# One step of a two-layer hybrid attention, recurrence and gated-FFN block

A Trainium2 kernel in Tile, and a series of changes to it. Each change is traced through the code, then its result is given.

The kernel keeps the residual stream `X` in SBUF as 8 feature chunks by 384 tokens and runs, for each of two layers, an `ffn`, a `mixer` and a second `ffn`. The operands of the `ffn` products and of the projections printed in `mixer` are split into a high and a low part, and each such product is issued as three matmuls by `mm3`, which accumulate in one PSUM bank. Between blocks, `Residual` gathers sums and squares with small matmuls, and `next_input` normalises `X`, applies the modulation vectors and splits the result into `hh` and `hl`. The modulation vectors in `modv` come from a `Pump` that streams `w_mod` in numbered steps spread over the other work, each group of steps ending in a write by `finish`. Tile orders engines by the accesses to each tile, and the pools limit how many tiles of one tag are live at once.

## The inputs

The reference program's inputs, by name, type and shape:

~~~text
x_prompt: float32 [1, 128, 1024]
x_sample: float32 [1, 256, 1024]
cache_ckv: float32 [1, 2, 128, 256]
cache_krope: float32 [1, 2, 128, 32]
state_lru: float32 [1, 2, 2, 512]
c: float32 [1, 1024]
c_ctx: float32 [1024]
w_mod: float32 [2, 1024, 9216]
b_mod: float32 [2, 9216]
ln_g: float32 [2, 3, 1024]
ln_b: float32 [2, 3, 1024]
w_ffn_up: float32 [2, 2, 1024, 5632]
w_ffn_down: float32 [2, 2, 2816, 1024]
w_in: float32 [2, 1024, 1696]
q_norm_g: float32 [2, 384]
kv_norm_g: float32 [2, 256]
w_uq: float32 [2, 384, 768]
w_ukv: float32 [2, 256, 1024]
conv_w: float32 [2, 4, 512]
conv_b: float32 [2, 512]
lru_w_a: float32 [2, 2, 8, 64, 64]
lru_b_a: float32 [2, 2, 512]
lru_w_x: float32 [2, 2, 8, 64, 64]
lru_b_x: float32 [2, 2, 512]
lru_lambda: float32 [2, 2, 512]
w_o: float32 [2, 1024, 1024]
~~~

## The kernel

This version passes the check below. Parts that the changes do not touch are left out, as marked.

~~~python
import math
from contextlib import ExitStack
import concourse.bass as bass
import concourse.tile as tile
from concourse import mybir
from concourse.masks import make_identity
from concourse._compat import with_exitstack
F32 = mybir.dt.float32
F32R = mybir.dt.float32r
AF = mybir.ActivationFunctionType
ALU = mybir.AluOpType
AX = mybir.AxisListType
PSUM = bass.MemoryType.PSUM
P = 128
D = 1024
KD = D // P
NC_TOK = 128
NL_TOK = 256
T = NC_TOK + NL_TOK
PAST = 128
DEPTH = 2
GRID_W = 64
H = 8
DN = 64
DR = 32
DV = 64
KV = 256
QL = 384
LW = 512
NLC = LW // P
LBD = 64
LRU_C = 8.0
CONV_W = 4
DFF = 2816
NF = DFF // P
O_CQ, O_KV, O_KR, O_UX, O_UG = 0, 384, 640, 672, 1184
N_MOD = 9
WM_AHEAD = 3
PIECE_AHEAD = 100
CHAIN_AHEAD = 200
ALPHA = (2.0 * DEPTH) ** 0.25
ATTN_SCALE = 1.0 / math.sqrt(DN + DR)
LN_EPS = 1e-5
RMS_EPS = 1e-6
ROPE_BASE = 10000.0
GELU_C = math.sqrt(2.0 / math.pi)
COND = ((0, NC_TOK), (NC_TOK, T))
HALF = KD // 2
def by_vector(*mods):
    return [([x], c, c + HALF, True) for x in mods for c in (0, HALF)]
def by_tensor(*mods):
    return [(list(mods), 0, KD, False)]
PUMPED = (by_vector((0, 2), (0, 3), (0, 4)) + by_tensor((0, 5)) + by_tensor((0, 6), (0, 7)) + by_tensor((0, 8), (1, 0))
          + by_vector((1, 1), (1, 3), (1, 4)) + by_tensor((1, 2)) + by_tensor((1, 5), (1, 6)) + by_tensor((1, 7))
          + by_tensor((1, 8)))
UP = [f for f in range(3, 21) if f % 3]
PLAN = ((UP, ()), (UP, ()), ((), ()), ((), ()))
NEXT_STEPS = (3, 3, 4, 3, 3)
MIX_STEPS = (14, 10)
@with_exitstack
def hybrid_step_kernel(ctx: ExitStack, tc: tile.TileContext, A):
    nc = tc.nc
    const = ctx.enter_context(tc.tile_pool(name="const", bufs=1))
    act = ctx.enter_context(tc.tile_pool(name="act", bufs=1))
    stage = ctx.enter_context(tc.tile_pool(name="stage", bufs=3))
    split_pool = ctx.enter_context(tc.tile_pool(name="split", bufs=3))
    wmp = ctx.enter_context(tc.tile_pool(name="wmp", bufs=3))
    tmp = ctx.enter_context(tc.tile_pool(name="tmp", bufs=2))
    ps_a = ctx.enter_context(tc.tile_pool(name="ps_a", bufs=4, space=PSUM))
    ps_g = ctx.enter_context(tc.tile_pool(name="ps_g", bufs=1, space=PSUM))
    ps_m = ctx.enter_context(tc.tile_pool(name="ps_m", bufs=3, space=PSUM))
    n_ps = [0]
    def acc_tile():
        n_ps[0] += 1
        return ps_a.tile([P, 512], F32, tag="acc", name=f"acc{n_ps[0]}")
    def misc_tile():
        n_ps[0] += 1
        return ps_m.tile([P, 512], F32, tag="ms", name=f"ms{n_ps[0]}")
    ident = const.tile([P, P], F32, name="ident")
    make_identity(nc, ident)
    ones32 = const.tile([P, 32], F32, name="ones32")
    nc.vector.memset(ones32, 1.0)
    mean_w = const.tile([P, P], F32, name="mean_w")
    nc.vector.memset(mean_w, 1.0 / D)
    zeros = const.tile([P, 6], F32, name="zeros")
    nc.vector.memset(zeros, 0.0)
    mhalf = const.tile([P, 4], F32, name="mhalf")
    nc.vector.memset(mhalf, -0.5)
    def selector(name, entries, n):
        t = const.tile([P, n], F32, name=name)
        nc.vector.memset(t, 0.0)
        for row, col, v in entries:
            nc.vector.memset(t[row : row + 1, col : col + 1], v)
        return t
# ... lines 95 to 113 left out
    def load_small(gi):
        rows = sum(ap.shape[0] for _, ap in groups[gi])
        nat = tmp.tile([P, P], F32, tag="nat", name=f"nat{gi}")
        r = 0
        for _, ap in groups[gi]:
            nc.sync.dma_start(nat[r : r + ap.shape[0], :], ap)
            r += ap.shape[0]
        ps = misc_tile()
        nc.tensor.transpose(ps[:, :rows], nat[:rows, :], ident[:rows, :rows])
        t = const.tile([P, rows], F32, name=f"small{gi}")
        nc.vector.tensor_copy(t, ps[:, :rows])
        r = 0
        for n, ap in groups[gi]:
            vec[n] = t[:, r : r + ap.shape[0]]
            r += ap.shape[0]
    load_small(0)
    sil = const.tile([P, KD, 32], F32, name="sil")
# ... lines 131 to 133 left out
    rows = const.tile([P, 2, 32], F32, name="rows")
# ... lines 135 to 137 left out
    modv = [const.tile([P, N_MOD, KD, 2], F32, name=f"modv{l}") for l in range(DEPTH)]
    class Pump:
        def __init__(self, groups):
            self.steps = []
            for gi, (mods, c0, c1, vector) in enumerate(groups):
                nk = 2 * KD // (len(mods) * (c1 - c0))
                self.steps += [(gi, mods, c0, c1, k, nk, vector) for k in range(0, KD, nk)]
            self.tiles, self.loaded, self.done, self.ready = {}, 0, 0, None
        def load(self, ahead):
            while self.loaded < min(len(self.steps), self.done + ahead):
                gi, mods, c0, c1, k, nk, _ = self.steps[self.loaded]
                wm = wmp.tile([P, 2 * D], F32, tag="wm", name=f"wm{gi}_{k}")
                w = (c1 - c0) * P
                joined = len(mods) > 1 and w == D and all(x == (mods[0][0], mods[0][1] + i) for i, x in enumerate(mods))
                parts = [(mods[0], len(mods) * w)] if joined else [(x, w) for x in mods]
                o = 0
                for (l, m), n in parts:
                    src = A["w_mod"][l, k * P : (k + nk) * P, m * D + c0 * P : m * D + c0 * P + n]
                    nc.sync.dma_start(wm[:, o : o + nk * n].rearrange("p (k c) -> p k c", k=nk),
                                      src.rearrange("(k p) c -> p k c", p=P))
                    o += nk * n
                self.tiles[self.loaded] = wm
                self.loaded += 1
        def step(self, n=1):
            for _ in range(n):
                self.finish()
                self.load(1)
                gi, mods, c0, c1, k0, nk, vector = self.steps[self.done]
                wm = self.tiles.pop(self.done)
                nm, ncc = len(mods), c1 - c0
                w = nm * ncc * P
                if k0 == 0:
                    self.ps, self.fresh, self.sum = ps_g.tile([P, 512], F32, tag="gm", name=f"gm{gi}"), True, None
                if vector:
                    self.add_vector(gi, wm[:, : nk * w].rearrange("p (k c) -> p k c", k=nk), k0)
                else:
                    wv = wm[:, : nk * w].rearrange("p (m k c) -> p k m c", m=nm, k=nk)
                    for kk in range(nk):
                        self.add_tensor(sil[:, k0 + kk, :], wv[:, kk].rearrange("p m (x g i) -> p g m x i", g=4, i=32),
                                        self.sum is None and k0 + kk == KD - 1)
                self.done += 1
                if k0 + nk == KD:
                    self.ready = (gi, mods, c0, c1)
                    if not vector:
                        self.finish()
        def finish(self):
            if self.ready is None:
                return
            gi, mods, c0, c1 = self.ready
            nm, ncc, self.ready = len(mods), c1 - c0, None
            if self.sum is not None:
                for r in range(2):
                    self.add_tensor(rows[:, r], self.sum[:, r].rearrange("p (m x g i) -> p g m x i", m=nm, g=4, i=32), r == 1)
            for i, (l, m) in enumerate(mods):
                tt = tmp.tile([P, ncc, 32], F32, tag="gmt", name=f"gmt{gi}{i}", bufs=1)
                nc.vector.transpose(tt.rearrange("p a b -> p (a b)"), self.ps[:, i * ncc * 32 : (i + 1) * ncc * 32])
                nc.vector.tensor_tensor(
                    modv[l][:, m, c0:c1], tt[:, :, 0:2],
                    vec[f"b_mod{l}"][:, m * KD + c0 : m * KD + c1].unsqueeze(2).to_broadcast([P, ncc, 2]), op=ALU.add)
        def add_tensor(self, lhsT, wv, stop):
            n = wv.shape[2] * wv.shape[3] * 32
            for g in range(4):
                nc.tensor.matmul(self.ps[32 * g : 32 * g + 32, :n], lhsT, wv[:, g], start=self.fresh, stop=stop)
            self.fresh = False
        def add_vector(self, gi, wv, k0):
            first = self.sum is None
            if first:
                self.sum = tmp.tile([P, 2, wv.shape[2]], F32, tag="gsum", name=f"gsum{gi}", bufs=1)
            for kk in range(wv.shape[1]):
                for r in range(2):
                    s = sil[:, k0 + kk, r : r + 1]
                    if first and kk == 0:
                        nc.vector.tensor_scalar_mul(self.sum[:, r], wv[:, kk], s)
                    else:
                        nc.vector.scalar_tensor_tensor(self.sum[:, r], wv[:, kk], s, self.sum[:, r], op0=ALU.mult, op1=ALU.add)
    pump = Pump([([(0, 0), (0, 1)], c, c + HALF, False) for c in (0, HALF)] + PUMPED)
    X = act.tile([P, KD, T], F32, name="X")
    def h_tiles(name):
        hh = act.tile([P, KD, T], F32R, tag="hh", name=f"hh_{name}")
        hl = act.tile([P, KD, T], F32R, tag="hl", name=f"hl_{name}")
        return hh, hl
    def load_x(pool):
        xn = []
        for i in range(T // P):
            xn.append(pool.tile([P, D], F32, name=f"xn{i}"))
            nc.sync.dma_start(xn[i], A["x_prompt"][0] if i == 0 else A["x_sample"][0, (i - 1) * P : i * P])
        for c in range(KD):
            ps = acc_tile()
            for i in range(T // P):
                nc.tensor.transpose(ps[:, i * P : (i + 1) * P], xn[i][:, c * P : (c + 1) * P], ident)
            nc.scalar.mul(X[:, c, :], ps[:, :T], ALPHA)
    def split_affine(hh, hl, c, G, B, swift=False):
        h32 = tmp.tile([P, T], F32, tag="t1", bufs=3, name=f"h32_{n_ps[0]}_{c}")
        for r, (t0, t1) in enumerate(COND):
            if swift and r == 0:
                nc.vector.tensor_scalar(hh[:, c, t0:t1], X[:, c, t0:t1], G[:, c, r : r + 1], B[:, c, r : r + 1],
                                        op0=ALU.mult, op1=ALU.add)
            else:
                nc.scalar.activation(hh[:, c, t0:t1], X[:, c, t0:t1], AF.Identity,
                                     bias=B[:, c, r : r + 1], scale=G[:, c, r : r + 1])
            if c % 2:
                nc.scalar.activation(h32[:, t0:t1], X[:, c, t0:t1], AF.Identity,
                                     bias=B[:, c, r : r + 1], scale=G[:, c, r : r + 1])
            else:
                nc.vector.tensor_scalar(h32[:, t0:t1], X[:, c, t0:t1], G[:, c, r : r + 1], B[:, c, r : r + 1],
                                        op0=ALU.mult, op1=ALU.add)
        nc.vector.tensor_tensor(hl[:, c, :], h32, hh[:, c, :].bitcast(F32), op=ALU.subtract)
    n_w = [0]
    def load_w(parts, turn=None):
        n_w[0] += 1
        ws = stage.tile([P, 2048], F32, tag="ws", name=f"ws{n_w[0]}")
        for view, src in parts:
            nc.sync.dma_start(view(ws), src)
        if turn is not None:
            turn(ws)
        return ws
    def load_rows(w, r0, nk, c0, ncol):
        def view(t):
            return t[:, : nk * ncol].rearrange("p (k c) -> p k c", c=ncol)
        return view(load_w([(view, w[r0 : r0 + nk * P, c0 : c0 + ncol].rearrange("(k p) c -> p k c", p=P))]))
    def piece(src):
        n_w[0] += 1
        _, a, b = src.shape
        parts = []
        for tag in ("wh", "wl"):
            t = split_pool.tile([P, 1024], F32R, tag=tag, name=f"{tag}{n_w[0]}")
            parts.append(t[:, : a * b].rearrange("p (a b) -> p a b", b=b))
        with tc.high_priority(offset=PIECE_AHEAD):
            nc.scalar.copy(parts[0], src)
            nc.vector.tensor_tensor(parts[1], src, parts[0].bitcast(F32), op=ALU.subtract)
        return parts
    newest = {}
    def mm3(ps, wh, wl, xh, xl, start, stop):
        nc.tensor.matmul(ps, wh, xh, start=start, stop=False)
        nc.tensor.matmul(ps, wh, xl, start=False, stop=False)
        newest["product"] = nc.tensor.matmul(ps, wl, xh, start=False, stop=stop)
    def fill(ins, n=1):
        with tc.high_priority(offset=CHAIN_AHEAD), tc.issue_after(ins.ins):
            pump.step(n)
    def product(ps, w, col, hh, hl, nk=KD):
        wh, wl = piece(w[:, :, col : col + P])
        for k in range(nk):
            mm3(ps, wh[:, k], wl[:, k], hh[:, k, :], hl[:, k, :], k == 0, k == nk - 1)
    def rstd_columns(ps, n, eps, name):
        v = tmp.tile([P, 4], F32, tag="v4", name=f"v_{name}")
        nc.vector.tensor_scalar(v[:, :n], ps, 1.0, eps, op0=ALU.mult, op1=ALU.add)
        r = tmp.tile([P, 4], F32, tag="r4", name=f"r_{name}")
        nc.gpsimd.tensor_tensor(r[:, :n], v[:, :n], mhalf[:, :n], op=ALU.pow)
        return r
    class Residual:
        broadcast = True
        def __init__(self, name, gate):
            self.name, self.gate = name, gate
            self.sums = [tmp.tile([P, T], F32, tag=f"sum{i}", name=f"sum{i}_{name}", bufs=1) for i in range(2)]
        def add(self, c, ps):
            last = c == KD - 1
            with tc.high_priority(offset=CHAIN_AHEAD) if last else ExitStack():
                for r, (t0, t1) in enumerate(COND):
                    nc.vector.scalar_tensor_tensor(X[:, c, t0:t1], ps[:, t0:t1], self.gate[:, c, r : r + 1], X[:, c, t0:t1],
                                                   op0=ALU.mult, op1=ALU.add)
                sq = self.sums[1]
                if c > 0:
                    sq = tmp.tile([P, T], F32, tag="sq", name=f"sq_{self.name}_{c}", bufs=3)
                nc.scalar.activation(sq, X[:, c, :], AF.Square)
            if c == 0:
                return
            if not last:
                nc.gpsimd.tensor_tensor(self.sums[0], X[:, 0, :] if c == 1 else self.sums[0], X[:, c, :], op=ALU.add)
                nc.gpsimd.tensor_tensor(self.sums[1], self.sums[1], sq, op=ALU.add)
                if c == KD - 2:
                    self.pt = [misc_tile() for _ in range(2)]
                    for j in range(2):
                        nc.tensor.matmul(self.pt[j][:, :3], mean_w, zeros[:, :3], start=True, stop=False)
                        self.columns(j, self.sums[j])
                    if self.broadcast:
                        self.pm = misc_tile()
                        nc.tensor.matmul(self.pm[:, :T], mean_w, self.sums[0], start=True, stop=False)
            else:
                self.tail = (X[:, c, :], sq)
        def columns(self, j, src, stop=False):
            for i in range(T // P):
                last = nc.tensor.matmul(self.pt[j][:, i : i + 1], src[:, i * P : (i + 1) * P], mean_w[:, 0:1],
                                        start=False, stop=stop and i == T // P - 1)
            return last
        def moments(self, fills=0):
            name = self.name
            if fills:
                fill(newest["product"])
            with tc.high_priority(offset=CHAIN_AHEAD):
                self.columns(0, self.tail[0], stop=True)
                if self.broadcast:
                    nc.tensor.matmul(self.pm[:, :T], mean_w, self.tail[0], start=False, stop=True)
                mean = tmp.tile([P, 4], F32, tag="v4", name=f"mean_{name}")
                nc.vector.tensor_copy(mean[:, :3], self.pt[0][:, :3])
                m2 = tmp.tile([P, 4], F32, tag="m2", name=f"m2_{name}")
                nc.vector.tensor_tensor(m2[:, :3], mean[:, :3], mean[:, :3], op=ALU.mult)
                last = self.columns(1, self.tail[1], stop=True)
                nc.vector.scalar_tensor_tensor(m2[:, :3], self.pt[1][:, :3], LN_EPS, m2[:, :3], op0=ALU.add, op1=ALU.subtract)
                rs = tmp.tile([P, 4], F32, tag="r4", name=f"r_{name}")
                nc.gpsimd.tensor_tensor(rs[:, :3], m2[:, :3], mhalf[:, :3], op=ALU.pow)
            if fills > 1:
                fill(last)
            return mean, rs
        def normalise(self, fills):
            _, rs = self.moments(fills)
            pm, pr = self.pm, misc_tile()
            with tc.high_priority(offset=CHAIN_AHEAD):
                for i in range(3):
                    last = nc.tensor.matmul(pr[:, i * P : (i + 1) * P], rs[:, i : i + 1].to_broadcast([P, P]), ident,
                                            start=True, stop=True)
            if fills > 2:
                fill(last, fills - 2)
            for c in range(KD):
                nc.vector.tensor_tensor(X[:, c, :], X[:, c, :], pm[:, :T], op=ALU.subtract)
                nc.vector.tensor_tensor(X[:, c, :], X[:, c, :], pr[:, :T], op=ALU.mult)
                yield c
    class LastResidual(Residual):
        broadcast = False
        def __init__(self, name, gate):
            super().__init__(name, gate)
            t = [wmp.tile([P, 2 * D], F32, tag="wm", name=f"last{i}") for i in range(3)]
            self.rows = [t[0][:, :D], t[0][:, D:], t[1][:, :D]]
            self.g, self.b = t[2][:, :D], t[2][:, D:]
            l = DEPTH - 1
            nc.sync.dma_start(self.g, A["ln_g"][l, 2].partition_broadcast(P))
            nc.sync.dma_start(self.b, A["ln_b"][l, 2].partition_broadcast(P))
        def add(self, c, ps):
            super().add(c, ps)
            pt = misc_tile()
            for i in range(3):
                nc.tensor.transpose(pt[:, i * P : (i + 1) * P], X[:, c, i * P : (i + 1) * P], ident)
            for i in range(3):
                (nc.vector.tensor_copy if i == 2 else nc.scalar.copy)(self.rows[i][:, c * P : (c + 1) * P], pt[:, i * P : (i + 1) * P])
        def finish(self, dsts):
            mean, rs = self.moments()
            for i, dst in enumerate(dsts):
                r = self.rows[i]
                for h in range(2):
                    s = slice(h * D // 2, (h + 1) * D // 2)
                    nc.vector.scalar_tensor_tensor(r[:, s], r[:, s], mean[:, i : i + 1], self.g[:, s], op0=ALU.subtract, op1=ALU.mult)
                    nc.vector.scalar_tensor_tensor(r[:, s], r[:, s], rs[:, i : i + 1], self.b[:, s], op0=ALU.mult, op1=ALU.add)
                    nc.sync.dma_start(dst[:, s], r[:, s])
    def boundary_vectors(l, s, nl, nm):
        g = vec["ln_g"][:, (3 * l + s) * KD : (3 * l + s + 1) * KD]
        b = vec["ln_b"][:, (3 * l + s) * KD : (3 * l + s + 1) * KD]
        gb, bb = (x.unsqueeze(2).to_broadcast([P, KD, 2]) for x in (g, b))
        G = tmp.tile([P, KD, 2], F32, tag="G", name=f"G{l}{s}")
        B = tmp.tile([P, KD, 2], F32, tag="B", name=f"B{l}{s}")
        ag = tmp.tile([P, 2, KD], F32, tag="ag", name=f"ag{l}{s}")
        nc.vector.scalar_tensor_tensor(G, modv[nl][:, nm + 1], 1.0, gb, op0=ALU.add, op1=ALU.mult)
        nc.vector.scalar_tensor_tensor(B, modv[nl][:, nm + 1], 1.0, bb, op0=ALU.add, op1=ALU.mult)
        nc.vector.tensor_tensor(B, B, modv[nl][:, nm], op=ALU.add)
        nc.vector.tensor_scalar_mul(ag[:, 0], g, ALPHA)
        nc.vector.tensor_scalar_mul(ag[:, 1], b, ALPHA)
        return G, B, ag
    def next_input(res, l, s, nl, nm, steps):
        pump.finish()
        G, B, ag = boundary_vectors(l, s, nl, nm)
        hh, hl = h_tiles(f"{nl}{nm}")
        for c in res.normalise(steps):
            split_affine(hh, hl, c, G, B, swift=c == 0)
        for c in range(KD):
            nc.gpsimd.tensor_scalar(X[:, c, :], X[:, c, :], ag[:, 0, c : c + 1], ag[:, 1, c : c + 1],
                                    op0=ALU.mult, op1=ALU.add)
        return hh, hl
    def ffn(l, s, hh, hl, up_steps, down_steps, first=None, residual=Residual):
        wu, wd = A["w_ffn_up"][l, s], A["w_ffn_down"][l, s]
        with tc.tile_pool(name=f"ffn{l}{s}", bufs=1) as fp:
            gh = fp.tile([P, NF, T], F32R, name=f"gh{l}{s}")
            gl = fp.tile([P, NF, T], F32R, name=f"gl{l}{s}")
            for j in range(NF // 2):
                if j == 0 and first is not None:
                    wg, wx = first
                else:
                    wg, wx = (load_rows(wu, 0, KD, o + 2 * P * j, 2 * P) for o in (0, DFF))
                for i in range(2):
                    f = 2 * j + i
                    pg, px = acc_tile(), acc_tile()
                    product(pg[:, :T], wg, i * P, hh, hl)
                    product(px[:, :T], wx, i * P, hh, hl)
                    a = tmp.tile([P, T], F32, tag="t1", bufs=3, name=f"a{l}{s}_{f}")
                    nc.scalar.activation(a, pg[:, :T], AF.Silu)
                    nc.vector.tensor_tensor(a, a, px[:, :T], op=ALU.mult)
                    nc.scalar.copy(gh[:, f, :], a)
                    nc.vector.tensor_tensor(gl[:, f, :], a, gh[:, f, :].bitcast(F32), op=ALU.subtract)
                    if f - 2 in up_steps:
                        pump.finish()
                    if f in up_steps:
                        pump.load(WM_AHEAD)
                        pump.step()
            m = 2 if s == 0 else 8
            pump.finish()
            gate = tmp.tile([P, KD, 2], F32, tag="gate", name=f"gate{l}{s}")
            nc.vector.tensor_scalar_mul(gate, modv[l][:, m], 0.5)
            res = residual(f"f{l}{s}", gate)
            for j in range(KD // 2):
                pp = [acc_tile(), acc_tile()]
                for f0, nf in ((0, 8), (8, 8), (16, 6)):
                    w = load_rows(wd, f0 * P, nf, 2 * P * j, 2 * P)
                    if 3 * j + f0 // 8 in down_steps:
                        pump.load(WM_AHEAD)
                        pump.step()
                    for i in range(2):
                        wh, wl = piece(w[:, :, i * P : (i + 1) * P])
                        for f in range(nf):
                            mm3(pp[i][:, :T], wh[:, f], wl[:, f],
                                gh[:, f0 + f, :], gl[:, f0 + f, :], f0 + f == 0, f0 + f == NF - 1)
                for i in range(2):
                    res.add(2 * j + i, pp[i])
        return res
    def token_scale(sq_chunks, sel, eps, name):
        st = misc_tile()
        n = len(sq_chunks)
        for g, sq in enumerate(sq_chunks):
            nc.tensor.matmul(st[32 * g : 32 * g + 32, :T], ones32, sq, start=True, stop=True)
        sb = tmp.tile([P, T], F32, tag="sum0", name=f"st_{name}", bufs=1)
        nc.vector.tensor_copy(sb[: 32 * n], st[: 32 * n, :T])
        pt = misc_tile()
        for i in range(3):
            nc.tensor.matmul(pt[:, i : i + 1], sb[: 32 * n, i * P : (i + 1) * P], sel[: 32 * n], start=True, stop=True)
        rs = rstd_columns(pt[:, :3], 3, eps, name)
        pr = misc_tile()
        for i in range(3):
            nc.tensor.matmul(pr[:, i * P : (i + 1) * P], rs[:, i : i + 1].to_broadcast([P, P]), ident, start=True, stop=True)
        return pr
    def mixer(l, hh, hl, steps):
        w_in = A["w_in"][l]
        with ExitStack() as es:
            def pool(name, **kw):
                return tc.tile_pool(name=f"{name}{l}", bufs=1, reuse_waits="tile", **kw)
            mp = es.enter_context(pool("mix"))
            kr = mp.tile([P, 512], F32, name=f"kr{l}")
            rr = mp.tile([P, T], F32, name=f"rr{l}")
            ckh = mp.tile([P, 2, 512], F32R, name=f"ckh{l}")
            ckl = mp.tile([P, 2, 512], F32R, name=f"ckl{l}")
            cqh = mp.tile([P, 3, T], F32R, name=f"cqh{l}")
            cql = mp.tile([P, 3, T], F32R, name=f"cql{l}")
            us = [mp.tile([P, T], F32, name=f"uc{l}{c}") for c in range(NLC)]
# ... lines 476 to 478 left out
            ckv = lp.tile([P, 2, 512], F32, name=f"ckv{l}")
# ... lines 480 to 487 left out
            nat = tmp.tile([P, KV], F32, tag="sq", bufs=3, name=f"cn{l}")
            nc.sync.dma_start(nat, A["cache_ckv"][0, l])
            natr = tmp.tile([P, DR], F32, tag="sq", bufs=3, name=f"crn{l}")
# ... lines 491 to 499 left out
            for j in range(2):
# ... lines 501 to 504 left out
                sq = tmp.tile([P, T], F32, tag="sq", name=f"sqkv{l}{j}", bufs=3)
# ... lines 506 to 520 left out
            ob = tmp.tile([P, KV], F32, tag="sq", name=f"ob{l}", bufs=3)
            nc.scalar.copy(ob, ps[:, :KV])
            nc.sync.dma_start(A["o_ckv"][0, l], ob)
            def turn(ws):
                v = ws[:, : KD * P].rearrange("p (k c) -> p k c", c=P)
                nc.gpsimd.tensor_copy(v[:, :, 96:112], v[:, :, 80:96])
                nc.gpsimd.tensor_copy(v[:, :, 112:128], v[:, :, 64:80])
# ... lines 528 to 532 left out
            krm = tmp.tile([P, T], F32, tag="t1", bufs=3, name=f"krm{l}")
# ... lines 534 to 540 left out
            ob = tmp.tile([P, DR], F32, tag="obr", name=f"obr{l}", bufs=1)
# ... lines 542 to 545 left out
            for j in range(3):
# ... lines 547 to 551 left out
                sq = tmp.tile([P, T], F32, tag="sq", name=f"sqq{l}{j}", bufs=3)
                nc.scalar.activation(sq, ps[:, :T], AF.Square)
                sqs.append(sq)
                h32 = tmp.tile([P, T], F32, tag="t1", bufs=3, name=f"cq32{l}{j}")
# ... lines 556 to 562 left out
            def gate_branch(c):
                if c % 2 == 0:
                    w_g[0] = load_rows(w_in, 0, KD, O_UG + c * P, 2 * P)
                ps = acc_tile()
                product(ps[:, :T], w_g[0], (c % 2) * P, hh, hl)
                s2 = tmp.tile([P, T], F32, tag="t1", bufs=3, name=f"gu{l}{c}")
                nc.scalar.activation(s2, ps[:, :T], AF.Square, scale=math.sqrt(0.044715))
                nc.vector.scalar_tensor_tensor(s2, s2, 1.0, ps[:, :T], op0=ALU.add, op1=ALU.mult)
                nc.scalar.activation(s2, s2, AF.Tanh, scale=GELU_C)
                nc.vector.scalar_tensor_tensor(s2, s2, 1.0, ps[:, :T], op0=ALU.add, op1=ALU.mult)
                nc.vector.scalar_tensor_tensor(us[c], us[c], 0.5, s2, op0=ALU.mult, op1=ALU.mult)
# ... lines 574 to 577 left out
            vt = qkv.tile([P, 4, H * DV], F32, name=f"vt{l}")
# ... lines 579 to 585 left out
            w_uq = A["w_uq"][l].rearrange("(k p) (h e) -> p k h e", p=P, h=H)
            def turn_q(ws):
                v = ws[:, :1536].rearrange("p (x e) -> p x e", e=P)
                nc.gpsimd.tensor_copy(v[:, :, 96:112], v[:, :, 80:96])
                nc.gpsimd.tensor_copy(v[:, :, 112:128], v[:, :, 64:80])
            def keys(hf):
                kT[hf] = qkv.tile([P, 4, 512], F32, tag="kT", name=f"kT{l}{hf}")
                wh, wl = piece(w_kv[:, :, 0, 256 * hf : 256 * hf + 256])
                for j in range(2):
                    ps = acc_tile()
                    for k in range(2):
                        mm3(ps, wh[:, k, j * P : (j + 1) * P], wl[:, k, j * P : (j + 1) * P], ckh[:, k, :], ckl[:, k, :], k == 0, k == 1)
                    nc.vector.tensor_copy(kT[hf][0:64, 2 * j, :], ps[0:64])
                    nc.scalar.copy(kT[hf][0:64, 2 * j + 1, :], ps[64:128])
                for h in range(4):
                    nc.sync.dma_start(kT[hf][64:96, h, :], kr[64:96, :])
            def values():
                wh, wl = piece(w_kv[:, :, 1, :])
                for t in range(4):
                    ps = acc_tile()
                    for k in range(2):
                        mm3(ps, ckh[:, k, t * P : (t + 1) * P], ckl[:, k, t * P : (t + 1) * P], wh[:, k], wl[:, k], k == 0, k == 1)
                    (nc.scalar.copy if t % 2 else nc.vector.tensor_copy)(vt[:, t, :], ps)
            def queries(hf):
                qT[hf] = qkv.tile([P, 4, T], F32, tag="qT", name=f"qT{l}{hf}")
# ... lines 611 to 613 left out
                for j in range(4):
# ... lines 615 to 620 left out
                    t2 = tmp.tile([P, T], F32, tag="t1", bufs=3, name=f"qr2{l}{hf}{j}")
# ... lines 622 to 638 left out
            for hp in range(H // 2):
# ... lines 640 to 643 left out
                ops = ps_m.tile([P, 512], F32, tag="ms", name=f"pv{l}{hp}")
                pTs = []
                for e in range(2):
# ... lines 647 to 650 left out
                    mx = tmp.tile([P, 4], F32, tag="mx", name=f"mx{l}{h}")
# ... lines 652 to 655 left out
                    pr_ = sp.tile([P, 896], F32, tag="p", name=f"p{l}{h}", bufs=2)
                    sm = tmp.tile([P, 4], F32, tag="sm", name=f"sm{l}{h}")
# ... lines 658 to 664 left out
                    pT = sp.tile([P, 896], F32, tag="pT", name=f"pT{l}{h}", bufs=2)
# ... lines 666 to 701 left out
    def conv(l, c, u, ps):
        def wk(k):
            i = (l * CONV_W + k) * NLC + c
            return vec["conv_w"][:, i : i + 1]
        nc.scalar.activation(u, ps[:, :T], AF.Identity, bias=vec["conv_b"][:, l * NLC + c : l * NLC + c + 1], scale=wk(2))
        for k in (0, 1, 3):
            s = k - 2
            for t0, t1 in COND:
                o0, o1 = max(t0, t0 - s), min(t1, t1 - s)
                nc.vector.scalar_tensor_tensor(u[:, o0:o1], ps[:, o0 + s : o1 + s], wk(k), u[:, o0:o1],
                                               op0=ALU.mult, op1=ALU.add)
    def load_gates(l):
# ... lines 714 to 721 left out
        ws = stage.tile([P, 2048], F32, tag="ws", name=f"wsg{l}")
# ... lines 723 to 726 left out
    def lru_steps(l, lp, gw, us):
        st = {}
        def gates(c):
            uh = lp.tile([P, T], F32R, tag="uch", name=f"uch{l}{c}")
            ul = lp.tile([P, T], F32R, tag="ucl", name=f"ucl{l}{c}")
# ... lines 732 to 734 left out
            tr, ti = (lp.tile([P, 2, T], F32, tag=n, name=f"{n}{l}{c}", bufs=2) for n in ("tr", "ti"))
# ... lines 736 to 742 left out
        def decay(c):
            tr, ti = st[c]
            av, s = (lp.tile([P, 2, T], F32, tag=n, name=f"{n}{l}{c}", bufs=b) for n, b in (("av", 1), ("s", 1)))
            for d in range(2):
                ix = (l * 2 + d) * NLC + c
                k = half_l[:, ix : ix + 1]
                nc.scalar.activation(av[:, d], tr[:, d], AF.Exp, bias=k, scale=k)
                nc.scalar.activation(tr[:, d], tr[:, d], AF.Tanh, bias=k, scale=k)
                nc.vector.scalar_tensor_tensor(ti[:, d], ti[:, d], 1.0, us[c], op0=ALU.add, op1=ALU.mult)
            nc.scalar.activation(s, av, AF.Square)
            nc.vector.scalar_tensor_tensor(tr, s, 1.0, tr, op0=ALU.add, op1=ALU.mult)
            st[c].append(av)
        def scan(c):
            tr, ti, av = st[c]
            nc.vector.tensor_tensor(ti, tr, ti, op=ALU.mult)
            for d in range(2):
                ix = (l * 2 + d) * NLC + c
                for t0, t1, init in ((0, P, 0.0), (P, T, vec["state"][:, ix : ix + 1])):
                    sl = slice(t0, t1) if d == 0 else slice(t1 - 1, t0 - 1 if t0 else None, -1)
                    nc.vector.tensor_tensor_scan(tr[:, d, sl], av[:, d, sl], ti[:, d, sl], init, op0=ALU.mult, op1=ALU.add)
                e = P - 1 if d == 0 else 0
                nc.scalar.copy(stf[:, ix : ix + 1], tr[:, d, e : e + 1])
            nc.vector.tensor_tensor(us[c], tr[:, 0], tr[:, 1], op=ALU.add)
        for c in range(0, NLC, 2):
# ... lines 767 to 773 left out
            for i in (c, c + 1):
                nc.scalar.activation(st[i][0], st[i][0], AF.Sqrt, scale=-0.25)
            scan(c)
            yield
# ... lines 778 to 781 left out
    G0 = const.tile([P, KD, 2], F32, name="G0")
    hh, hl = h_tiles("in")
    with tc.tile_pool(name="init", bufs=1, side="right", reuse_waits="tile") as ip:
        pump.load(3)
        load_x(ip)
    first = [load_rows(A["w_ffn_up"][0, 0], 0, KD, o, 2 * P) for o in (0, DFF)]
    for i in range(2):
        pump.step(4)
        cs = slice(i * HALF, (i + 1) * HALF)
        nc.vector.tensor_scalar(G0[:, cs], modv[0][:, 1, cs], 1.0, 1.0 / ALPHA, op0=ALU.add, op1=ALU.mult)
        for c in range(i * HALF, (i + 1) * HALF):
            split_affine(hh, hl, c, G0, modv[0][:, 0])
    load_small(1)
    load_small(2)
    tab = const.tile([P, T], F32, name="tab")
    nc.sync.dma_start(tab, A["tab"])
    stf = const.tile([P, DEPTH * 2 * NLC], F32, name="stf")
    hb = const.tile([P, 2, 16], F32, name="hb")
    nc.vector.tensor_scalar_mul(hb[:, 0], vec["b_a"], 0.5)
    nc.vector.tensor_scalar_mul(hb[:, 1], vec["b_x"], 0.5)
    half_l = const.tile([P, 16], F32, name="half_l")
    lam = vec["lam"]
    sp_t = [const.tile([P, 16], F32, name=f"spt{i}") for i in range(4)]
    na, ee, s1, s2 = sp_t
    nc.vector.tensor_scalar_mul(na, lam, -1.0)
    nc.vector.tensor_tensor(na, na, lam, op=ALU.min)
    nc.scalar.activation(ee, na, AF.Exp)
    nc.vector.tensor_scalar(s1, ee, 2.0, None, op0=ALU.add)
    nc.vector.reciprocal(s1, s1)
    nc.vector.tensor_tensor(s1, s1, ee, op=ALU.mult)
    nc.vector.tensor_tensor(s2, s1, s1, op=ALU.mult)
    nc.vector.memset(half_l, 2.0 / 21.0)
    for k in range(19, 0, -2):
        nc.vector.tensor_tensor(half_l, half_l, s2, op=ALU.mult)
        nc.vector.tensor_scalar(half_l, half_l, 2.0 / k, None, op0=ALU.add)
    nc.vector.tensor_tensor(half_l, half_l, s1, op=ALU.mult)
    nc.vector.tensor_scalar(na, lam, -1.0, 0.0, op0=ALU.mult, op1=ALU.max)
    nc.vector.tensor_tensor(half_l, half_l, na, op=ALU.add)
    nc.vector.tensor_scalar_mul(half_l, half_l, -0.5 * LRU_C)
    for l in range(DEPTH):
        last = l + 1 == DEPTH
        res = ffn(l, 0, hh, hl, *PLAN[2 * l], first=first if l == 0 else None)
        hh, hl = next_input(res, l, 0, l, 3, NEXT_STEPS[3 * l])
        res = mixer(l, hh, hl, MIX_STEPS[l])
        hh, hl = next_input(res, l, 1, l, 6, NEXT_STEPS[3 * l + 1])
        res = ffn(l, 1, hh, hl, *PLAN[2 * l + 1], residual=LastResidual if last else Residual)
        if not last:
            hh, hl = next_input(res, l, 2, l + 1, 0, NEXT_STEPS[2])
    res.finish([A["o_prompt"][0], A["o_sample"][0, :P], A["o_sample"][0, P:]])
    ps = misc_tile()
    nc.tensor.transpose(ps[:16, :P], stf, ident)
    so = tmp.tile([P, P], F32, tag="nat", name="so")
    nc.vector.tensor_copy(so[:16], ps[:16, :P])
    nc.sync.dma_start(A["o_state"].rearrange("b l d (r p) -> (b l d r) p", p=P), so[:16])
_INS = ["x_prompt", "x_sample", "cache_ckv", "cache_krope", "state_lru", "c", "c_ctx", "w_mod", "b_mod", "ln_g", "ln_b",
        "w_ffn_up", "w_ffn_down", "w_in", "q_norm_g", "kv_norm_g", "w_uq", "w_ukv", "conv_w", "conv_b", "lru_w_a",
        "lru_b_a", "lru_w_x", "lru_b_x", "lru_lambda", "w_o"]
_OUTS = [("o_prompt", (1, 128, 1024)), ("o_sample", (1, 256, 1024)), ("o_ckv", (1, 2, 128, 256)),
         ("o_krope", (1, 2, 128, 32)), ("o_state", (1, 2, 2, 512))]
def _constants():
# ... lines 842 to 844 left out
    t = np.arange(NL_TOK)
    ang = np.concatenate([(t // GRID_W).astype(np.float32)[:, None] * inv,
                          (t % GRID_W).astype(np.float32)[:, None] * inv], axis=1).astype(np.float32)
    tab = np.ones((P, T), np.float32)
    tab[64:96, NC_TOK:] = np.tile(np.cos(ang).astype(np.float32).T, (2, 1))
    sin = np.sin(ang).astype(np.float32).T
    tab[96:, :NC_TOK] = 0.0
    tab[96:, NC_TOK:] = np.concatenate([-sin, sin], axis=0)
    return {"tab": tab}
def kernel(**inputs):
    import numpy as _np
# ... lines 856 to 863 left out
    for name, a in data.items():
        arrays[f"in_{name}_dram"] = a
        aps[name] = nc.dram_tensor(f"in_{name}_dram", a.shape, _mybir.dt.from_np(a.dtype), kind="ExternalInput").ap()
    for name, shape in _OUTS:
        aps[name] = nc.dram_tensor(f"{name}_dram", shape, F32, kind="ExternalOutput").ap()
# ... lines 869 to 873 left out
~~~

## The check

Each version is built for the chip and then run in the instruction-level simulator with its race detector on. The run must end, and the outputs must be finite and agree with the reference within bounds. A version can fail by a data race (a PSUM bank conflict among them), a semaphore race, a deadlock, NaN or inf, wrong values, a read of memory that it has not written, or a refusal by the build. The simulator fills memory that was never written with NaN and refuses most reads of bytes that still belong to an earlier tile. Tile gives a tile its slot at its first write; tiles of one tag take their slots in the order in which the code first writes them, while other ready work may be reordered; a deadlock over slots is found when the kernel is built.

## Change 1, to the kernel above

~~~diff
--- before.py
+++ after.py
@@ -226,15 +226,11 @@
             for i in range(T // P):
                 nc.tensor.transpose(ps[:, i * P : (i + 1) * P], xn[i][:, c * P : (c + 1) * P], ident)
             nc.scalar.mul(X[:, c, :], ps[:, :T], ALPHA)
-    def split_affine(hh, hl, c, G, B, swift=False):
+    def split_affine(hh, hl, c, G, B):
         h32 = tmp.tile([P, T], F32, tag="t1", bufs=3, name=f"h32_{n_ps[0]}_{c}")
         for r, (t0, t1) in enumerate(COND):
-            if swift and r == 0:
-                nc.vector.tensor_scalar(hh[:, c, t0:t1], X[:, c, t0:t1], G[:, c, r : r + 1], B[:, c, r : r + 1],
-                                        op0=ALU.mult, op1=ALU.add)
-            else:
-                nc.scalar.activation(hh[:, c, t0:t1], X[:, c, t0:t1], AF.Identity,
-                                     bias=B[:, c, r : r + 1], scale=G[:, c, r : r + 1])
+            nc.scalar.activation(hh[:, c, t0:t1], X[:, c, t0:t1], AF.Identity,
+                                 bias=B[:, c, r : r + 1], scale=G[:, c, r : r + 1])
             if c % 2:
                 nc.scalar.activation(h32[:, t0:t1], X[:, c, t0:t1], AF.Identity,
                                      bias=B[:, c, r : r + 1], scale=G[:, c, r : r + 1])
@@ -266,14 +262,10 @@
             nc.scalar.copy(parts[0], src)
             nc.vector.tensor_tensor(parts[1], src, parts[0].bitcast(F32), op=ALU.subtract)
         return parts
-    newest = {}
     def mm3(ps, wh, wl, xh, xl, start, stop):
         nc.tensor.matmul(ps, wh, xh, start=start, stop=False)
         nc.tensor.matmul(ps, wh, xl, start=False, stop=False)
-        newest["product"] = nc.tensor.matmul(ps, wl, xh, start=False, stop=stop)
-    def fill(ins, n=1):
-        with tc.high_priority(offset=CHAIN_AHEAD), tc.issue_after(ins.ins):
-            pump.step(n)
+        nc.tensor.matmul(ps, wl, xh, start=False, stop=stop)
     def product(ps, w, col, hh, hl, nk=KD):
         wh, wl = piece(w[:, :, col : col + P])
         for k in range(nk):
@@ -305,9 +297,9 @@
                 nc.gpsimd.tensor_tensor(self.sums[0], X[:, 0, :] if c == 1 else self.sums[0], X[:, c, :], op=ALU.add)
                 nc.gpsimd.tensor_tensor(self.sums[1], self.sums[1], sq, op=ALU.add)
                 if c == KD - 2:
-                    self.pt = [misc_tile() for _ in range(2)]
+                    self.pt = misc_tile()
+                    nc.tensor.matmul(self.pt[:, :6], mean_w, zeros, start=True, stop=False)
                     for j in range(2):
-                        nc.tensor.matmul(self.pt[j][:, :3], mean_w, zeros[:, :3], start=True, stop=False)
                         self.columns(j, self.sums[j])
                     if self.broadcast:
                         self.pm = misc_tile()
@@ -316,37 +308,27 @@
                 self.tail = (X[:, c, :], sq)
         def columns(self, j, src, stop=False):
             for i in range(T // P):
-                last = nc.tensor.matmul(self.pt[j][:, i : i + 1], src[:, i * P : (i + 1) * P], mean_w[:, 0:1],
-                                        start=False, stop=stop and i == T // P - 1)
-            return last
-        def moments(self, fills=0):
+                nc.tensor.matmul(self.pt[:, 2 * i + j : 2 * i + j + 1], src[:, i * P : (i + 1) * P], mean_w[:, 0:1],
+                                 start=False, stop=stop and i == T // P - 1)
+        def moments(self):
             name = self.name
-            if fills:
-                fill(newest["product"])
             with tc.high_priority(offset=CHAIN_AHEAD):
-                self.columns(0, self.tail[0], stop=True)
+                self.columns(0, self.tail[0])
+                self.columns(1, self.tail[1], stop=True)
                 if self.broadcast:
                     nc.tensor.matmul(self.pm[:, :T], mean_w, self.tail[0], start=False, stop=True)
-                mean = tmp.tile([P, 4], F32, tag="v4", name=f"mean_{name}")
-                nc.vector.tensor_copy(mean[:, :3], self.pt[0][:, :3])
+                mv = self.pt[:, :6].rearrange("p (a b) -> p a b", b=2)
                 m2 = tmp.tile([P, 4], F32, tag="m2", name=f"m2_{name}")
-                nc.vector.tensor_tensor(m2[:, :3], mean[:, :3], mean[:, :3], op=ALU.mult)
-                last = self.columns(1, self.tail[1], stop=True)
-                nc.vector.scalar_tensor_tensor(m2[:, :3], self.pt[1][:, :3], LN_EPS, m2[:, :3], op0=ALU.add, op1=ALU.subtract)
+                nc.scalar.activation(m2[:, :3], mv[:, :, 0], AF.Square)
+                nc.vector.scalar_tensor_tensor(m2[:, :3], mv[:, :, 1], LN_EPS, m2[:, :3], op0=ALU.add, op1=ALU.subtract)
                 rs = tmp.tile([P, 4], F32, tag="r4", name=f"r_{name}")
                 nc.gpsimd.tensor_tensor(rs[:, :3], m2[:, :3], mhalf[:, :3], op=ALU.pow)
-            if fills > 1:
-                fill(last)
-            return mean, rs
-        def normalise(self, fills):
-            _, rs = self.moments(fills)
+            return mv, rs
+        def normalise(self):
+            _, rs = self.moments()
             pm, pr = self.pm, misc_tile()
-            with tc.high_priority(offset=CHAIN_AHEAD):
-                for i in range(3):
-                    last = nc.tensor.matmul(pr[:, i * P : (i + 1) * P], rs[:, i : i + 1].to_broadcast([P, P]), ident,
-                                            start=True, stop=True)
-            if fills > 2:
-                fill(last, fills - 2)
+            for i in range(3):
+                nc.tensor.matmul(pr[:, i * P : (i + 1) * P], rs[:, i : i + 1].to_broadcast([P, P]), ident, start=True, stop=True)
             for c in range(KD):
                 nc.vector.tensor_tensor(X[:, c, :], X[:, c, :], pm[:, :T], op=ALU.subtract)
                 nc.vector.tensor_tensor(X[:, c, :], X[:, c, :], pr[:, :T], op=ALU.mult)
@@ -369,7 +351,9 @@
             for i in range(3):
                 (nc.vector.tensor_copy if i == 2 else nc.scalar.copy)(self.rows[i][:, c * P : (c + 1) * P], pt[:, i * P : (i + 1) * P])
         def finish(self, dsts):
-            mean, rs = self.moments()
+            mv, rs = self.moments()
+            mean = tmp.tile([P, 4], F32, tag="v4", name=f"mean_{self.name}")
+            nc.vector.tensor_copy(mean[:, :3], mv[:, :, 0])
             for i, dst in enumerate(dsts):
                 r = self.rows[i]
                 for h in range(2):
@@ -391,11 +375,12 @@
         nc.vector.tensor_scalar_mul(ag[:, 1], b, ALPHA)
         return G, B, ag
     def next_input(res, l, s, nl, nm, steps):
+        pump.step(steps)
         pump.finish()
         G, B, ag = boundary_vectors(l, s, nl, nm)
         hh, hl = h_tiles(f"{nl}{nm}")
-        for c in res.normalise(steps):
-            split_affine(hh, hl, c, G, B, swift=c == 0)
+        for c in res.normalise():
+            split_affine(hh, hl, c, G, B)
         for c in range(KD):
             nc.gpsimd.tensor_scalar(X[:, c, :], X[:, c, :], ag[:, 0, c : c + 1], ag[:, 1, c : c + 1],
                                     op0=ALU.mult, op1=ALU.add)
~~~

The change removes the `fill` scheduling and the `swift` path, runs the pump steps at the start of `next_input`, and keeps both sets of moment sums in one interleaved PSUM tile. Two things are to be checked: whether both column sets of `pt` accumulate intact under its single `start=True` matmul, and whether every `modv` slice is written before `boundary_vectors` or a gate reads it.

The line `nc.tensor.matmul(self.pt[:, :6], mean_w, zeros, start=True, stop=False)` writes zeros to columns 0 to 5 on 128 partitions. `columns` then adds with `start=False` into column `2 * i + j`, six distinct columns. `pm` is another `misc_tile`, a full 512-column bank. The Trainium skill's page "PSUM — Partial Sum Buffer" says a start flag clears bits in its own bank, and that a matmul without it adds where the bit is set. The bits of all six columns are set by that matmul and stay set, so both sums accumulate intact.

The pump has 72 steps: 8 run in the opening, 12 in each layer-0 `ffn`, 14 and 10 are handed to the mixers, and `next_input` runs 3, 3, 4, 3, 3 ahead of `boundary_vectors`. Its readers need steps 20, 32, 44, 52 and 68 and find 23, 40, 56, 59 and 72. The `ffn` gates need 12, 40, 56 and 72 and find 20, 52, 56 and 72. In `next_input` and `ffn`, `pump.finish()` precedes the reader and completes a pending vector group. The mixers, whose gate lines are left out, start at 23 and 59 steps as they did before the change, so every slice is written first.

Verdict: it passes the check.

Result: the version passed the check.

## Change 2, on top of change 1

~~~diff
--- before.py
+++ after.py
@@ -51,8 +51,7 @@
 def by_tensor(*mods):
     return [(list(mods), 0, KD, False)]
 PUMPED = (by_vector((0, 2), (0, 3), (0, 4)) + by_tensor((0, 5)) + by_tensor((0, 6), (0, 7)) + by_tensor((0, 8), (1, 0))
-          + by_vector((1, 1), (1, 3), (1, 4)) + by_tensor((1, 2)) + by_tensor((1, 5), (1, 6)) + by_tensor((1, 7))
-          + by_tensor((1, 8)))
+          + by_vector((1, 1), (1, 3), (1, 4)) + by_tensor((1, 2)) + by_tensor((1, 5), (1, 6)) + by_tensor((1, 7), (1, 8)))
 UP = [f for f in range(3, 21) if f % 3]
 PLAN = ((UP, ()), (UP, ()), ((), ()), ((), ()))
 NEXT_STEPS = (3, 3, 4, 3, 3)
@@ -375,7 +374,6 @@
         nc.vector.tensor_scalar_mul(ag[:, 1], b, ALPHA)
         return G, B, ag
     def next_input(res, l, s, nl, nm, steps):
-        pump.step(steps)
         pump.finish()
         G, B, ag = boundary_vectors(l, s, nl, nm)
         hh, hl = h_tiles(f"{nl}{nm}")
~~~

The change merges modulations `(1, 7)` and `(1, 8)` into one pump group and drops `pump.step(steps)` from `next_input`. Two things are to be checked: whether the steps left in `ffn` and `mixer` write each `modv` slice before its first reader, and whether the merged group's weights and sums fit one `wm` tile and one `gm` bank.

With `pump.step(steps)` gone, steps run only in the opening (8), in the layer-0 `ffn` calls (12 each through `UP`) and in the mixers (`MIX_STEPS` hands out 14 and 10). The printed layer-0 readers hold: slices 3 and 4 need 20 and find 20, slice 7 needs 32 and finds 34, and the slice 8 gate needs 40 and finds 46. `modv[1][:, 1]` needs 44 and finds 46.

`ffn(1, 0)` has `PLAN[2]` = `((), ())`, so the count is still 46 at `nc.vector.tensor_scalar_mul(gate, modv[l][:, m], 0.5)` with `l` = 1 and `m` = 2. The group for `(1, 2)` owns steps 53 to 56, so nothing has written that slice; `pump.finish()` above it completes only groups already stepped.

The merged group fits: 2 × 1024 columns fill one `wm` tile, and `n` = 2 × 8 × 32 = 512 fills one bank. Its steps 65 to 72 lie beyond the 56 ever run, so slices 7 and 8 stay unwritten too, but their readers come later in the code. The gate reads unwritten `modv[1]`.

Verdict: it reads memory that it has not written, or goes out of bounds.

Result: the version read memory that it had not written, or went out of bounds.

~~~text
RuntimeError: Attempt to read data for sbuf tensor modv1_122 (id: 18) accessed memory that's uninitialized
~~~

## Change 3, on top of change 1

~~~diff
--- before.py
+++ after.py
@@ -51,8 +51,7 @@
 def by_tensor(*mods):
     return [(list(mods), 0, KD, False)]
 PUMPED = (by_vector((0, 2), (0, 3), (0, 4)) + by_tensor((0, 5)) + by_tensor((0, 6), (0, 7)) + by_tensor((0, 8), (1, 0))
-          + by_vector((1, 1), (1, 3), (1, 4)) + by_tensor((1, 2)) + by_tensor((1, 5), (1, 6)) + by_tensor((1, 7))
-          + by_tensor((1, 8)))
+          + by_vector((1, 1), (1, 3), (1, 4)) + by_tensor((1, 2)) + by_tensor((1, 5), (1, 6)) + by_tensor((1, 7), (1, 8)))
 UP = [f for f in range(3, 21) if f % 3]
 PLAN = ((UP, ()), (UP, ()), ((), ()), ((), ()))
 NEXT_STEPS = (3, 3, 4, 3, 3)
~~~

The change merges the separate pump groups for modulations `(1, 7)` and `(1, 8)` into one `by_tensor` group. Two things are to be checked: whether the joined load into `wm` matches the layout that `step` and `finish` read for two modulations, and whether enough pump steps have run for `modv[1][:, 7]` to be written before `boundary_vectors` reads it.

For the merged group `w` = 8 × 128 = 1024 = `D` and `(1, 8)` follows `(1, 7)`, so `joined` is true. One DMA brings columns 7168 to 9216 of `w_mod[1]`, ending at `N_MOD` × `D`, and fills the 2048 columns of `wm` with module 7 then module 8. `step` reads `"p (m k c) -> p k m c"` with `m` = 2 and `k` = 1, which is that order. `add_tensor` writes `n` = 2 × 8 × 32 = 512 columns, the 512 fp32 values the Trainium skill's page "PSUM — Partial Sum Buffer" gives one bank. `finish` takes 256 columns for each `i`, so each modulation finds its own sums.

The group owns steps 65 to 72. Steps spent before the last `next_input` are 8 + 12 + 3 + 14 + 3 + 12 + 4 + 3 + 10 = 69, counting `MIX_STEPS`. `pump.step(steps)` runs 3 more, and step 72 ends in `self.finish()` because the group is not a vector one. `boundary_vectors` stands below it, so `modv[1][:, 7]` is written before the read.

Verdict: it passes the check.

Result: the version passed the check.
